# A change to a kernel

A Trainium2 kernel in raw Bass. Each change is traced through the code before it is run; then its result is given, and at the end why.

## The inputs

From the reference program:

~~~python
D_MODEL = 1024
BATCH = 1
SEQ = 512
DEPTH = 2
GRID_W = 64
CTX_LEN = 256
HEAD_DIM = 64
A_HEADS = 8
A_KV_HEADS = 2
B_HEADS = 8
Q_BLOCK = 128
NA_ROWS_MAX = 8
NA_COLS = 16
ROPE_THETA = 10000.0
GLA_HEADS = 4
GLA_DK = D_MODEL // 2
GLA_DV = D_MODEL
GLA_GATE_RANK = 16
GLA_GATE_NORM = 16.0
GLA_CHUNK = 64
N_EXPERTS = 16
EC_CAPACITY = 2
EXPERT_FF = 1024
N_EVEN = (DEPTH + 1) // 2
N_ODD = DEPTH // 2
ATTN_SIZES = (A_HEADS * HEAD_DIM, A_KV_HEADS * HEAD_DIM, A_KV_HEADS * HEAD_DIM, B_HEADS * HEAD_DIM, B_HEADS * HEAD_DIM, B_HEADS * HEAD_DIM)
ATTN_HEADS = (A_HEADS, A_KV_HEADS, A_KV_HEADS, B_HEADS, B_HEADS, B_HEADS)
ATTN_IN = A_HEADS * HEAD_DIM + 2 * A_KV_HEADS * HEAD_DIM + 3 * B_HEADS * HEAD_DIM
ATTN_MIX = (A_HEADS + B_HEADS) * HEAD_DIM
GLA_SIZES = (GLA_DK, GLA_DK, GLA_DV, GLA_DV, GLA_GATE_RANK, GLA_GATE_RANK)
GLA_IN = 2 * GLA_DK + 2 * GLA_DV + 2 * GLA_GATE_RANK
EPS = 1e-6
kernel_name = 'hybrid_gqa_natten_gla_ecmoe_prefix'
~~~

The reference program's inputs, by name, type and shape:

~~~text
x: float32 [1, 512, 1024]
c: float32 [1, 1024]
ctx: float32 [1, 256, 1024]
c_ctx: float32 [1024]
ada_w: float32 [2, 1024, 6144]
ada_b: float32 [2, 6144]
norm1_g: float32 [2, 1024]
norm2_g: float32 [2, 1024]
attn_w_in: float32 [1, 1024, 2304]
attn_w_out: float32 [1, 1024, 1024]
a_q_norm: float32 [1, 64]
a_k_norm: float32 [1, 64]
b_q_norm: float32 [1, 64]
b_k_norm: float32 [1, 64]
na_rpb: float32 [1, 8, 15, 31]
gla_w_in: float32 [1, 1024, 3104]
gla_gk_w_f: float32 [1, 16, 512]
gla_gk_b_f: float32 [1, 512]
gla_gk_w_b: float32 [1, 16, 512]
gla_gk_b_b: float32 [1, 512]
gla_o_norm: float32 [1, 256]
gla_w_out: float32 [1, 1024, 1024]
moe_router: float32 [2, 1024, 16]
moe_w_gate: float32 [2, 16, 1024, 1024]
moe_w_up: float32 [2, 16, 1024, 1024]
moe_w_down: float32 [2, 16, 1024, 1024]
~~~

## The kernel

This version passes the check below. Parts that the changes do not touch are left out, as marked.

~~~python
from collections import namedtuple
from contextlib import ExitStack
# ... lines 3 to 8 stand in the diff
ALU = mybir.AluOpType
ACT = mybir.ActivationFunctionType
X_AXIS = mybir.AxisListType.X
def named(**things):
    return namedtuple("Named", list(things))(**things)
P = 128
D = 1024
KD = D // P
LAT, CTX = 512, 256
TOK = LAT + CTX
LT, CT = LAT // P, CTX // P
TT = LT + CT
# ... lines 21 to 25 left out
E = 16
FF = 1024
CAP_L, CAP_C = 2 * LAT // E, 2 * CTX // E
G_H, G_DK, G_DV, CHUNK = 4, 128, 256, 64
EPS = 1e-6
MASKED = -1e30
BW = 512
SLOTS = 6
# ... lines 34 to 38 left out
def shape_constants():
# ... lines 40 to 48 left out
    cos = np.concatenate([tabs[0][0], tabs[0][0], tabs[1][0], tabs[1][0]], 1)
    sin = np.concatenate([-tabs[0][1], tabs[0][1], -tabs[1][1], tabs[1][1]], 1)
    rope = np.concatenate([cos, sin], 1).reshape(LT, P, 2 * HD).transpose(1, 0, 2)
    out[:, C_ROPE:C_ROPE + LT * P] = rope.reshape(P, LT * P)
    j, i = np.arange(P)[:, None], np.arange(P)[None, :]
# ... lines 54 to 57 left out
    out[:, C_FLIP:] = np.kron(np.eye(2), np.eye(GRID_W)[::-1])
    return out
def build(nc, A, out, stop=None):
    ctx = ExitStack()
    with ctx:
        def sb(name, shape, dt=F32):
            return ctx.enter_context(nc.sbuf_tensor(name, shape, dt))
# ... lines 65 to 71 stand in the diff
        SC = sb("SC", [P, KD, 2])
        SCT = sb("SCT", [P, 2, KD, 2])
        MCOL = sb("MCOL", [P, 2, 48, 2])
        ACOL = sb("ACOL", [P, 2, 2, KD, 2])
        MROW = sb("MROW", [P, 2, D])
        GA = sb("GA", [P, 2, HD])
        GB = sb("GB", [P, 2])
        RW = sb("RW", [P, 2, KD, E])
        ONORM = sb("ONORM", [P, G_DV])
# ... lines 81 to 97 stand in the diff
        ACC = [nc.dram_tensor(f"moe_sum_{l}", ((TOK, LAT)[l], D), F32, kind="Internal").ap() for l in range(2)]
        ACT_CONSTS, POOL_CONSTS = 16 * 4, 16 * 16
        passed = sem("passed")
        plan = [(("ada", 0, c), c) for c in range(4)]
        plan += [(("win", c), c % 2) for c in range(5)]
        plan += [(("ada", l, c), 5) for l in range(2) for c in range(12) if (l, c) > (0, 3)]
        plan += [(("wout", 0, h), s) for h, s in enumerate((2, 5))]
        plan += [(("moe", 0, e, s), s) for e in range(E) for s in range(SLOTS)]
        plan += [(("gla", c), 3 + c % 3) for c in range(6)]
        plan += [(("wout", 1, h), s) for h, s in enumerate((5, 3))]
        plan += [(("moe", 1, e, s), s) for e in range(E) for s in range(SLOTS)]
        place, filled = {}, [0] * SLOTS
        for name, s in plan:
            place[name] = (s, filled[s])
            filled[s] += 1
        slot_full = [sem(f"slot_full{s}") for s in range(SLOTS)]
        slot_free = [sem(f"slot_free{s}") for s in range(SLOTS)]
        consts_loaded, small_loaded = sem("consts_loaded"), sem("small_loaded")
        engine_done = {k: sem(f"phase_done_{k}") for k in ("pe", "dve", "act", "pool")}
        def slot(name, k=KD):
            return RING[:, place[name][0], :].rearrange("p (k n) -> p k n", k=k)
# ... lines 119 to 127 stand in the diff
            return slot_free[place[name][0]]
        def begin(eng, me, n):
            for k, s in engine_done.items():
                if k != me:
                    eng.wait_ge(s, n)
        def end(eng, me):
            eng.drain().then_inc(engine_done[me], 1)
# ... lines 135 to 144 left out
        def dve_after(ins):
            steps["dve"] += 1
            ins.then_inc(dve_step, 1)
            nc.vector.wait_ge(dve_step, steps["dve"])
# ... lines 149 to 156 left out
        def group(tag, *names):
            return named(**{n: sem(f"{n}_{tag}") for n in names})
        def uses(sems, counts):
            sems = sems._asdict()
            out, before = [], {k: 0 for k in sems}
            for c in counts:
                out.append(named(**sems, n=named(**before)))
                before = {k: before[k] + c[k] for k in before}
            return out
        ada_s = group("ada", "product", "rows", "turned", "cols")
        norm_s = dict(zip(((0, 0), (0, 1), (1, 0), (1, 1)), uses(
            group("norm", "sumsq", "inverse", "rstd", "xhat", "turned", "evac_act", "evac_dve", "stored0", "stored1"),
            [dict(sumsq=t, inverse=1, rstd=1, xhat=t, turned=t, evac_act=t, evac_dve=t, stored0=8 * t * w,
                  stored1=8 * t * w) for t, w in ((TT, 0), (TT, 1), (TT, 0), (LT, 1))])))
        prj = group("prj", "product", "squares", "inverse", "rstd", "v_out", "scaled", "stage",
                    "turned", "evac")
        att = group("att", "scores", "biased", "negmax", "probs", "normal", "turned", "evac_act",
                    "evac_dve", "mixed", "evac_mix")
        outp = uses(group("out", "gate_turned", "gate_act", "product", "added"),
# ... lines 176 to 186 stand in the diff
        mg = group("mg", "squares", "inverse", "rstd", "scaled", "turned", "evac")
        block = ctx.enter_context(nc.Block())
        wout_a2 = sem("wout_a2")
        wz_loaded = sem("wz_loaded")
        acc_cleared = [sem(f"moe_sum_cleared{l}") for l in range(2)]
# ... lines 192 to 197 stand in the diff
        ada_at |= {(2, 2 * i + 1): [x] for i, x in enumerate(ada_steps(0, (2, 3, 4, 5)))}
        ada_at |= {(3, 5 * i + 3): [x] for i, x in enumerate(ada_steps(1, range(6)))}
        ADA_ROWS = XR[0:2, 7800:8824]
        V = xr(0, TT, (A_KV + B_H) * HD)
        QK_A = RING[:, 2, 0:5 * TOK].rearrange("p (j t) -> p j t", j=5)
        QK_B = RING[:, 3:5, :].rearrange("p s n -> p (s n)")[:, 0:8 * TOK].rearrange("p (j t) -> p j t", j=8)
        def qk(j, n=1):
            return QK_A[:, j:j + n] if j < 5 else QK_B[:, j - 5:j - 5 + n]
        BIAS = RING[:, 0:2, :].rearrange("p s n -> p (s n)")[:, 0:B_H * NSH * GRID_W]
        BIAS_N = B_H * NSH * GRID_W // BW
        PROB = xr(3840, 3, TOK)
        PROBT = xr(3840 + 3 * TOK, 2, TOK)
        SQ = xr(3840, 2, BW)
        STAGE = xr(3840 + 1024, 2, BW)
        ROT = xr(3840 + 2048, BW)
# ... lines 213 to 248 left out
        def _(sp):
            sp.dma_start(H[:, 0:LT, :], A["x"][0].rearrange("(t p) d -> p t d", p=P)).then_inc(h_loaded, 16)
            def load(name, src, dst=None):
                s, n = place[name]
                if n:
                    sp.wait_ge(slot_free[s], n)
                sp.dma_start(slot(name) if dst is None else dst, src).then_inc(slot_full[s], 16)
            def load_ada(l, c):
                load(("ada", l, c), A["ada_w"][l].rearrange("(p k) n -> p k n", p=P)[:, :, c * BW:(c + 1) * BW])
            def after_phase(n):
                for done in engine_done.values():
                    sp.wait_ge(done, n)
            def load_experts(l, ready):
                w3 = [A[w][l].rearrange("e (p k) n -> p e k n", p=P)
                      for w in ("moe_w_gate", "moe_w_up", "moe_w_down")]
                def half_matrix(s, e):
                    return w3[s // 2][:, bass.ds(e, 1) if not isinstance(e, int) else slice(e, e + 1),
                                      4 * (s % 2):4 * (s % 2) + 4, :].rearrange("p e k n -> p (e k) n")
                for s, wait in ready:
# ... lines 268 to 278 stand in the diff
                     slot(("win", c))[:, :, 0:hi - lo])
            for c in range(2):
                load_ada(0, c)
            sp.dma_start(H[:, LT:TT, :], A["ctx"][0].rearrange("(t p) d -> p t d", p=P)).then_inc(h_loaded, 16)
            for c in range(2, 4):
# ... lines 284 to 292 left out
            sp.wait_ge(bias_copied, 48)
# ... lines 294 to 301 left out
            sp.wait_ge(att.scores, N_A)
# ... lines 303 to 311 left out
            load_experts(0, [(s, {0: lambda: sp.wait_ge(att.biased, B_H * LT),
# ... lines 313 to 323 left out
            sp.dma_start(out.rearrange("(t p) d -> p t d", p=P), H[:, 0:LT, :]).then_inc(out_stored, 16)
            sp.wait_ge(out_stored, 16)
        @block.tensor
        def _(pe):
            mm = nc.tensor.matmul
            def ada(where):
                for what, l, i in ada_at.get(where, ()):
                    if what == "chunk":
# ... lines 332 to 340 left out
                        last.then_inc(ada_s.product, 1)
# ... lines 342 to 376 left out
            def out_projection(l, tiles, MIXT):
# ... lines 378 to 383 left out
                for t in range(tiles):
                    if t >= 2:
                        pe.wait_ge(s.added, s.n.added + t - 1)
# ... lines 387 to 391 left out
                    last.then_inc(s.product, 1)
                pe.drain().then_inc(free(("wout", l, 0)), 1)
                pe.drain().then_inc(free(("wout", l, 1)), 1)
            def route(l, tiles):
# ... lines 396 to 398 left out
                for t in range(tiles):
                    last = nc.tensor.transpose(bank(5 + t // 4)[0:48, (t % 4) * P:(t % 4 + 1) * P],
                                               xr(7300, TT, 48)[:, t, :], ident)
                last.then_inc(s.turned, 1)
                pe.wait_ge(s.packed, s.n.packed + 1)
                n = NSLOT[l]
                for i in range(2):
                    last = nc.tensor.transpose(bank(4)[0:n, 128 + i * E:128 + (i + 1) * E],
                                               STAT[0:E, 96 + i * 96:96 + i * 96 + n], ident[0:E, 0:E])
# ... lines 408 to 456 stand in the diff
            for i in range(6):
                ada((0, i))
            end(pe, "pe")
            begin(pe, "pe", 1)
            norm_turn(0, 0, TT)
# ... lines 462 to 476 left out
            for u, (c, t) in enumerate(units):
# ... lines 478 to 486 left out
                last.then_inc(prj.product, 1)
# ... lines 488 to 494 left out
            def attend(first, N):
                for i in range(first, N + 3):
                    if i < N:
# ... lines 498 to 505 left out
                        mm(bank(b0 + 1)[:, 0:CTX], q, key[:, LAT:TOK], start=True, stop=True).then_inc(att.scores, 1)
# ... lines 507 to 565 left out
            for c in range(2):
                wait_full(pe, ("gla", c))
                for j in range(G_H):
                    for lo, hi in ((0, LAT), (LAT, TOK))[:1 + c]:
# ... lines 570 to 573 left out
                        last.then_inc(gp.product, 1)
                pe.drain().then_inc(free(("gla", c)), 1)
            for lo, hi in ((0, LAT), (LAT, TOK)):
# ... lines 577 to 579 left out
                last.then_inc(gp.product, 1)
            for c in range(2, 6):
                wait_full(pe, ("gla", c))
                for t in range(TT if c < 4 else LT):
# ... lines 584 to 587 left out
                    last.then_inc(gp.product, 1)
# ... lines 589 to 675 left out
        def _(dve):
            v = nc.vector
            def ada(where):
                for what, l, i in ada_at.get(where, ()):
                    if what == "turn":
                        dve.wait_ge(ada_s.turned, 6 * l + i + 1)
                        v.tensor_tensor(MCOL[:, l, i * KD:(i + 1) * KD, :],
                                        bank(7)[:, 0:16].rearrange("p (k w) -> p k w", w=2),
                                        VCOL[:, l, i * KD:(i + 1) * KD].unsqueeze(2).to_broadcast([P, KD, 2]),
                                        ALU.add).then_inc(ada_s.cols, 1)
                        if i in (1, 4):
                            dve.wait_ge(ada_s.cols, 6 * l + i + 1)
                            at = 48 + KD * (i // 3)
# ... lines 689 to 691 left out
            def norm(l, w, tiles):
# ... lines 693 to 695 left out
                v.reciprocal(STAT[:, 8:8 + tiles], MSR[:, 0:tiles]).then_inc(s.inverse, 1)
                dve.wait_ge(s.rstd, s.n.rstd + 1)
                for t in range(tiles + 1):
                    if t < tiles:
                        v.tensor_scalar(xhat[:, t, :], H[:, t, :], MSR[:, t:t + 1], None, ALU.mult).then_inc(s.xhat, 1)
# ... lines 701 to 710 left out
            def residual(l, tiles):
# ... lines 712 to 716 left out
                for t in range(tiles):
                    dve.wait_ge(s.product, s.n.product + t + 1)
# ... lines 719 to 721 left out
                    v.engine_nop().then_inc(s.added, 1)
            def route(l, tiles):
# ... lines 724 to 732 left out
                v.tensor_tensor(lg[:, 0:tiles], ps, small[:, 0:tiles].unsqueeze(2).to_broadcast([P, tiles, E]),
                                ALU.subtract).then_inc(s.shifted, 1)
# ... lines 735 to 741 left out
                v.engine_nop().then_inc(s.aff, 1)
# ... lines 743 to 751 left out
                pack = STAT[0:E, 96:288]
                dve_after(v.tensor_copy(pack[:, 0:CAP_L], idx[0:E, :]))
                dve_after(v.tensor_copy(pack[:, 96:96 + CAP_L], work[0:E, :]))
                if tiles > LT:
                    dve_after(v.tensor_scalar(pack[:, CAP_L:96], idx[32:48, 0:CAP_C], float(LAT), None, ALU.add))
                    dve_after(v.tensor_copy(pack[:, 96 + CAP_L:192], work[32:48, 0:CAP_C]))
                v.engine_nop().then_inc(s.packed, 1)
                dve.wait_ge(s.routed, s.n.routed + 1)
                n = NSLOT[l]
                dve_after(v.memset(IDXT[:, :], 0))
                dve_after(v.tensor_copy(IDXT[0:n, 0:E], bank(4)[0:n, 128:128 + E]))
# ... lines 763 to 795 stand in the diff
                    dve.wait_ge((s.readback0, s.readback1)[t % 2], s.n.readback0 + 16 * (t // 2 + 1))
                    b = buf[:, t % 2, :]
                    dve_after(v.tensor_tensor(b, b, MROW[:, 0 if t < LT else 1, :], ALU.mult))
                    v.tensor_tensor(H[:, t, :], H[:, t, :], b, ALU.add).then_inc(s.added, 1)
            dve.wait_ge(cond_exp, 1)
            cv = VCOL[:, 0, 64:80].rearrange("p (w k) -> p k w", w=2)
            dve_after(v.tensor_scalar(SCT[:, 1], SCT[:, 0], 1.0, None, ALU.add))
            dve_after(v.reciprocal(SCT[:, 0], SCT[:, 1]))
            v.tensor_tensor(SC[:, :, :], SCT[:, 0], cv, ALU.mult).then_inc(cond_ready, 1)
            dve.wait_ge(consts_loaded, ACT_CONSTS)
            dve.wait_ge(small_loaded, POOL_CONSTS)
            v.tensor_scalar(GA[:, 0, :], GA[:, 0, :], HD ** -0.5, None, ALU.mult)
            v.tensor_scalar(GB[:, 0:1], GB[:, 0:1], HD ** -0.5, None, ALU.mult)
# ... lines 809 to 815 left out
            for u, (c, t) in enumerate([(c, t) for c in range(5) for t in range(TT)]):
                if c == 4:
                    dve.wait_ge(prj.product, u + 1)
                    v.engine_nop().then_inc(prj.scaled, 1)
# ... lines 820 to 867 left out
                v.engine_nop().then_inc(prj.stage, 1)
# ... lines 869 to 871 left out
            def softmax(first, N):
                nbias = 0
                for i in range(first, N + 3):
                    if i < N:
# ... lines 876 to 879 left out
                        if u.biased:
                            nbias += 1
                            lo = (u.head * NSH + (ROWS - 2 - 2 * u.t)) * GRID_W
                            v.tensor_tensor(bank(b0), bank(b0), BIAS[:, lo:lo + LAT], ALU.add).then_inc(att.biased, 1)
# ... lines 884 to 890 left out
                    if first <= j < N:
# ... lines 892 to 895 left out
                        v.tensor_scalar(pr, pr, SM[:, 9:10], None, ALU.mult).then_inc(att.normal, 1)
# ... lines 897 to 900 left out
                    if first <= j < N:
# ... lines 902 to 904 left out
                        v.tensor_copy(PROBT[:, j % 2, LAT:TOK], bank(5)[:, 0:CTX]).then_inc(att.evac_dve, 1)
            softmax(0, N_A)
            for i in range(0, BIAS_N, 2):
                dve.wait_ge(bias_flipped, i + 1)
                v.tensor_copy(BIAS[:, i * BW:(i + 1) * BW], bank(i % 4)).then_inc(bias_evac_dve, 1)
# ... lines 910 to 930 left out
            for i, (d, j) in enumerate(gates):
                dve.wait_ge(gp.gate_abs, i + 1)
                bcol = VCOL[:, 1, 80 + 4 * d + j:81 + 4 * d + j]
                v.tensor_scalar(GTMP, bank(4 + 2 * (i % 2), 2)[:, 0:TOK], bcol, 0.0, ALU.add, ALU.min).then_inc(gp.gate_x, 1)
# ... lines 935 to 944 left out
                v.engine_nop().then_inc(gp.cum, 1)
# ... lines 946 to 950 left out
            for h in range(G_H):
                for d in range(2):
# ... lines 953 to 963 left out
                    for eo in range(2):
                        sl = slice(eo * CHUNK, (eo + 1) * CHUNK)
                        last = v.tensor_tensor(qz4[:, :, eo, sl], q4[:, :, sl], e4[:, :, sl], ALU.mult)
                        dve_after(last)
                    v.engine_nop().then_inc(gs.qdec, 1)
# ... lines 969 to 972 left out
                    v.tensor_tensor(L.TMP[:, LAT:TOK], cum[:, cx:cx + 1].to_broadcast([P, CTX]), cum[:, LAT:TOK],
                                    ALU.subtract).then_inc(gs.diff, 1)
                    dve.wait_ge(gs.e_neg, n + 1)
                    v.tensor_tensor(L.KI, L.KI, GK[:, h, 0:LAT], ALU.mult).then_inc(gs.kinv, 1)
                    dve.wait_ge(gs.e_diff, n + 1)
                    v.tensor_tensor(L.KS, L.TMP, GK[:, h, :], ALU.mult).then_inc(gs.kst, 1)
                for d in range(2):
# ... lines 980 to 988 left out
                    v.engine_nop().then_inc(gs.a_out, 1)
                for i in range(2 * LT):
                    for d in range(2):
                        L = lanes[d]
                        if i < 2 * LT - 1:
# ... lines 994 to 999 left out
                            v.scalar_tensor_tensor(out=L.S[:, (i + 1) % 2, :], in0=L.S[:, i % 2, :],
                                                   scalar=L.DEC[:, c:c + 1], in1=bank(4 * d + 2)[:, 256:512],
                                                   op0=ALU.mult, op1=ALU.add).then_inc(gs.state, 1)
                        if i % 2:
# ... lines 1004 to 1008 left out
                            first = (i < LT)
                            if first:
                                v.tensor_copy(o, ob).then_inc(gs.o_out, 1)
                            else:
                                dve.wait_ge(gs.o_out, k - 1)
                                v.tensor_tensor(o, o, ob, ALU.add).then_inc(gs.o_out, 1)
# ... lines 1015 to 1021 left out
            for t in range(LT):
# ... lines 1023 to 1025 left out
                v.tensor_tensor(GO[:, t, :], GO[:, t, :], OG[:, t, :], ALU.mult).then_inc(mg.scaled, 1)
# ... lines 1027 to 1038 left out
        def _(act):
            a = nc.scalar.activation
            def ada(where):
                for what, l, i in ada_at.get(where, ()):
                    if what == "chunk":
                        act.wait_ge(ada_s.product, 12 * l + i + 1)
                        if i % 2 == 0 and (l, i) != (0, 0):
                            act.wait_ge(ada_s.turned, 6 * l + i // 2)
                        a(ADA_ROWS[:, (i % 2) * BW:(i % 2 + 1) * BW], bank(7)[0:2, :], ACT.Copy).then_inc(ada_s.rows, 1)
            def norm(l, w, tiles):
                s = norm_s[(l, w)]
                for t in range(tiles):
                    act_after(a(sq_junk, H[:, t, :], ACT.Square, accum_out=STAT[:, 304 + t:305 + t]))
                    act.drain().then_inc(s.sumsq, 1)
                act.wait_ge(s.inverse, s.n.inverse + 1)
                a(MSR[:, 0:tiles], STAT[:, 8:8 + tiles], ACT.Sqrt).then_inc(s.rstd, 1)
                for u in range(tiles):
                    act.wait_ge(s.turned, s.n.turned + u + 1)
                    st = 0 if u < LT else 1
                    for k in range(4):
                        last = a(UT[:, k, u * P:(u + 1) * P], bank(2 * (u % 2))[:, k * P:(k + 1) * P], ACT.Identity,
                                 bias=MCOL[:, l, 3 * w * KD + k, st:st + 1], scale=ACOL[:, l, w, k, st:st + 1])
# ... lines 1061 to 1089 stand in the diff
                    eng.dma_start(VCOL[:, l, at:at + KD * n].rearrange("p (v k) -> p v k", k=KD),
                                  src.rearrange("(v p k) -> p v k", p=P, k=KD)).then_inc(
                                      vec_loaded if at >= 64 else consts_loaded, 16)
            vectors(act, 0, ((64, A["c"][0]), (72, A["c_ctx"])))
            act.dma_start(CONST[:, :], A["shape_constants"]).then_inc(consts_loaded, 16)
# ... lines 1095 to 1121 left out
            for u, (c, t) in enumerate(act_units):
                b = bank(u % 4)
                act.wait_ge(prj.product, u + 1)
# ... lines 1125 to 1128 left out
                if c == 1:
                    a(V[:, t, 0:P], b[:, P:2 * P], ACT.Copy).then_inc(prj.v_out, 1)
                elif c == 3:
                    a(V[:, t, P:P + 256], b[:, 256:512], ACT.Copy).then_inc(prj.v_out, 1)
                elif c == 4:
                    a(V[:, t, P + 256:P + 512], b[:, 0:256], ACT.Copy).then_inc(prj.v_out, 1)
# ... lines 1135 to 1145 left out
            def exponentials(first, N):
                for i in range(first, N + 3):
# ... lines 1148 to 1157 left out
                    if first <= j < N:
# ... lines 1159 to 1161 left out
                        if heads[j].t < LT:
                            a(PROBT[:, j % 2, 0:LAT], bank(4), ACT.Copy).then_inc(att.evac_act, 1)
# ... lines 1164 to 1166 left out
                    if first <= j < N:
                        u = heads[j]
                        act.wait_ge(att.mixed, j + 1)
                        a(UT[u.base:u.base + HD, u.mix, u.t * P:(u.t + 1) * P], bank(6)[u.base:u.base + HD, 0:P],
                          ACT.Copy).then_inc(att.evac_mix, 1)
            exponentials(0, N_A)
            for i in range(1, BIAS_N, 2):
                act.wait_ge(bias_flipped, i + 1)
                a(BIAS[:, i * BW:(i + 1) * BW], bank(i % 4), ACT.Copy).then_inc(bias_evac_act, 1)
# ... lines 1176 to 1179 left out
            a(by_slice(MROW[:, 0, :]), bank(4, 2).rearrange("p (k x) -> p k x", k=KD), ACT.Copy).then_inc(outp[0].gate_act, 1)
# ... lines 1181 to 1204 left out
            def out_bank():
                act.wait_ge(gp.product, n_out + 1)
                return bank(n_out % 4)
            for c in range(2):
                for j in range(G_H):
                    if c == 0:
                        a(GQ[:, j, :], out_bank(), ACT.Copy, scale=G_DK ** -0.5).then_inc(gp.evac_act, 1)
                        n_out += 1
                    else:
                        for lo, hi in ((0, LAT), (LAT, TOK)):
                            a(GK[:, j, lo:hi], out_bank()[:, 0:hi - lo], ACT.Copy).then_inc(gp.evac_act, 1)
                            n_out += 1
            for lo, hi in ((0, LAT), (LAT, TOK)):
                a(ZT[:, lo:hi], out_bank()[0:48, 0:hi - lo], ACT.Copy).then_inc(gp.evac_act, 1)
                n_out += 1
            for c in range(2, 4):
                for t in range(TT):
                    a(GV[:, t, (c - 2) * BW:(c - 1) * BW], out_bank(), ACT.Copy).then_inc(gp.evac_act, 1)
                    n_out += 1
            for c in range(4, 6):
                for t in range(LT):
                    a(OG[:, t, (c - 4) * BW:(c - 3) * BW], out_bank(), ACT.Silu).then_inc(gp.evac_act, 1)
                    n_out += 1
            for i, (d, j) in enumerate(gates):
# ... lines 1229 to 1232 left out
                a(GLN, bank(4 + 2 * (i % 2), 2)[:, 0:TOK], ACT.Abs, bias=bcol).then_inc(gp.gate_abs, 1)
# ... lines 1234 to 1239 left out
            for h in range(G_H):
# ... lines 1241 to 1251 left out
                for d in range(2):
                    L = lanes[d]
                    act.wait_ge(gs.kturned, 2 * h + d + 1)
                    a(L.KS, bank(4 * d, 2)[:, 0:TOK], ACT.Copy).then_inc(gs.kst_out, 1)
            end(act, "act")
            begin(act, "act", 11)
            for t in range(LT):
                for h in range(G_H):
                    a(xr(9216, G_DV), GO[:, t, h * G_DV:(h + 1) * G_DV], ACT.Square,
                      accum_out=STAT[:, 4 * t + h:4 * t + h + 1]).then_inc(mg.squares, 1)
                    act.wait_ge(mg.squares, 4 * t + h + 1)
            act.wait_ge(mg.inverse, 1)
            a(STAT[:, 0:16], STAT[:, 32:48], ACT.Sqrt).then_inc(mg.rstd, 1)
# ... lines 1265 to 1273 left out
            a(by_slice(MROW[:, 0, :]), bank(4, 2).rearrange("p (k x) -> p k x", k=KD), ACT.Copy).then_inc(outp[1].gate_act, 1)
# ... lines 1275 to 1283 left out
        def _(pool):
# ... lines 1285 to 1297 left out
            for at, src in ((80, A["gla_gk_b_f"]), (84, A["gla_gk_b_b"])):
                pool.dma_start(VCOL[:, 1, at:at + 4], src[0].rearrange("(j p) -> p j", p=P), allow_slow_non_contiguous=True).then_inc(small_loaded, 16)
# ... lines 1300 to 1307 left out
            def store_rows(l, tiles):
                s = norm_s[(l, 1)]
                for t in range(tiles):
                    pool.wait_ge(s.xhat, s.n.xhat + t + 1)
                    pool.dma_start(XH[l][t * P:(t + 1) * P, :], xhat[:, t, :]).then_inc((s.stored0, s.stored1)[t % 2], 16)
                pool.wait_ge(s.stored0, s.n.stored0 + 16 * ((tiles + 1) // 2))
# ... lines 1314 to 1346 stand in the diff
                buf = xr(0, 2, D)
                for t in range(tiles):
                    if t >= 2:
                        pool.wait_ge(s.added, s.n.added + t - 1)
                    pool.dma_start(buf[:, t % 2, :], ACC[l][t * P:(t + 1) * P, :]).then_inc((s.readback0, s.readback1)[t % 2], 16)
# ... lines 1352 to 1411 left out
~~~

## The check

Each version is built for the chip and then run in the instruction-level simulator with its race detector on. The run must end, and the outputs must be finite and agree with the reference within bounds. A version can fail by a data race, a semaphore race, a deadlock, NaN or inf, wrong values, a read of memory that it has not written, or a refusal by the build. The simulator fills memory that was never written with NaN and refuses most reads of bytes that still belong to an earlier tile.

## Change 1, to the kernel above

~~~diff
--- before.py
+++ after.py
@@ -3,6 +3,8 @@
 import numpy as np
 import concourse.bass as bass
 from concourse import mybir
+F32R = mybir.dt.float32r
+WBUF = 3
 F32 = mybir.dt.float32
 U32 = mybir.dt.uint32
 I32 = mybir.dt.int32
@@ -65,7 +67,6 @@
         def sem(name):
             return ctx.enter_context(nc.semaphore(name))
         H = sb("H", [P, TT, D])
-        UT = sb("UT", [P, KD, TOK])
         RING = sb("RING", [P, SLOTS, SLOT])
         CONST = sb("CONST", [P, C_ALL])
         VCOL = sb("VCOL", [P, 2, 88])
@@ -81,17 +82,9 @@
         GKW = sb("GKW", [48, G_H * G_DK])
         WZ = sb("WZ", [P, KD, 48])
         STAT = sb("STAT", [P, 320])
-        XR = sb("XR", [P, 9984])
         PS = ctx.enter_context(nc.psum_tensor("PS", [P, 8 * BW], F32))
         def bank(b, n=1):
             return PS[:, b * BW:(b + n) * BW]
-        def xr(at, *shape):
-            n = int(np.prod(shape))
-            assert at + n <= 9984
-            v = XR[:, at:at + n]
-            return v if len(shape) == 1 else v.rearrange(
-                "p (a b) -> p a b" if len(shape) == 2 else "p (a b c) -> p a b c",
-                **dict(zip("abc", shape)))
         ident = CONST[:, C_ID:C_ID + P]
         RPB = nc.dram_tensor("rpb_scratch", (96 + B_H * DR * DC + 96,), F32, kind="Internal").ap()
         XH = [nc.dram_tensor(f"xhat_{l}", ((TOK, LAT)[l], D), F32, kind="Internal").ap() for l in range(2)]
@@ -119,9 +112,23 @@
         def wait_full(eng, name):
             s, n = place[name]
             eng.wait_ge(slot_full[s], 16 * (n + 1))
-        GATE, UP, DOWN = 1, 3, 5
-        def wait_product(eng, l, matrix, e):
-            eng.wait_ge(slot_free[matrix], e + (place[("moe", l, 0, matrix)][1] + 1))
+        GU, DN = 16, 8
+        def first_slice(e):
+            return e * (GU + DN) - DN if not isinstance(e, int) else max(0, e * (GU + DN) - DN)
+        def slices(e):
+            last = isinstance(e, int) and e == E
+            first = isinstance(e, int) and e == 0
+            gu = [] if last else [(i, i // 4, i % 4, e) for i in range(GU)]
+            dn = [] if first else [(i, i // 4, i % 4, e - 1) for i in range(GU, GU + DN)]
+            return [(x - (GU if last else 0), *rest) for x, *rest in gu + dn]
+        def buffer_of(e, i):
+            return (first_slice(e) + i) % WBUF if isinstance(e, int) else (first_slice(1) + i) % WBUF
+        def parts_done(e, i):
+            if isinstance(e, int):
+                g = first_slice(e) + i
+                return g - g // 4 + (0 if g % 4 == 3 else 1)
+            g = first_slice(1) + i
+            return (e - 1) * 18 + g - g // 4 + (0 if g % 4 == 3 else 1)
         def apart(eng):
             eng.sem_inc(passed, 1)
         def free(name):
@@ -176,11 +183,12 @@
                     [dict(gate_turned=1, gate_act=1, product=t, added=t) for t in (TT, LT)])
         routing = ("logits", "shifted", "exps", "aff", "turned", "packed", "routed", "gate_turned", "gate_act")
         rt = uses(group("route", *routing), [dict.fromkeys(routing, 1)] * 2)
-        once = ("silu", "hidden", "h_turned", "routes", "idx_next")
-        ahead = ("x_turned", "xt_act", "xt_dve", "ht_act", "ht_dve", "y_act", "y_dve")
-        moe = uses(group("moe", "zeroed", "gathered", "scattered", "readback0", "readback1", "added", *once, *ahead),
+        once = ("silu", "hidden", "h_turned", "routes", "idx_next", "ht_high", "ht_low", "y_act", "y_dve")
+        ahead = ("x_turned", "xt_act", "xt_dve", "xt_high", "xt_low")
+        moe = uses(group("moe", "zeroed", "gathered", "scattered", "readback0", "readback1", "added", *once, *ahead,
+                         "padded", "high", "low", "used"),
                    [dict(zeroed=1, gathered=16 * (E + 1), scattered=16 * (E + 1), readback0=8 * t, readback1=8 * t,
-                         added=t, **dict.fromkeys(once, E), **dict.fromkeys(ahead, E + 1)) for t in (TT, LT)])
+                         added=t, padded=1, high=24 * E, low=18 * E, used=24 * E, **dict.fromkeys(once, E), **dict.fromkeys(ahead, E + 1)) for t in (TT, LT)])
         gp = group("gp", "product", "evac_act", "z_out", "gate_x", "gate_abs", "gate_exp", "gate_ln", "cum", "raw")
         gs = group("gs", "e_pos", "e_neg", "diff", "e_diff", "qdec", "kinv", "kst", "kturned", "kst_out",
                    "s0", "s0_out", "a_done", "a_out", "upd", "state", "o_done", "o_out")
@@ -192,6 +200,21 @@
         IDXT, GATET = sb("IDXT", [96, E + 1], I32), sb("GATET", [96, E])
         IDXG, IDXS, GCUR = sb("IDXG", [96, 1], I32), sb("IDXS", [96, 1], I32), sb("GCUR", [96, 1])
         NSLOT = [CAP_L + CAP_C, CAP_L]
+        NPAD = CAP_L + CAP_C
+        with ExitStack() as shared:
+            UT = shared.enter_context(nc.sbuf_tensor("UT", [P, KD, TOK], F32))
+            XR = shared.enter_context(nc.sbuf_tensor("XR", [P, 9984], F32))
+        WSPLIT = sb("WSPLIT", [P, WBUF, 2, D], F32R)
+        sb("XR_below", [P, 9984 - 4 * KD * NPAD])
+        XSPLIT = sb("XSPLIT", [P, 2, KD, NPAD], F32R)
+        HSPLIT = sb("HSPLIT", [P, 2, KD, NPAD], F32R)
+        def xr(at, *shape):
+            n = int(np.prod(shape))
+            assert at + n <= 9984
+            v = XR[:, at:at + n]
+            return v if len(shape) == 1 else v.rearrange(
+                "p (a b) -> p a b" if len(shape) == 2 else "p (a b c) -> p a b c",
+                **dict(zip("abc", shape)))
         def ada_steps(l, vectors):
             return [x for v in vectors for x in (("chunk", l, 2 * v), ("chunk", l, 2 * v + 1), ("turn", l, v))]
         ada_at = {(0, i): [x] for i, x in enumerate(ada_steps(0, (0, 1)))}
@@ -268,11 +291,16 @@
                     wait()
                     sp.wait_ge(slot_free[s], place[("moe", l, 0, s)][1])
                     sp.dma_start(RING[:, s, :].rearrange("p (k n) -> p k n", k=4), half_matrix(s, 0)).then_inc(slot_full[s], 16)
-                with sp.Fori(1, E) as e:
-                    for s in range(SLOTS):
+                def refill(slots, e):
+                    for s in slots:
                         sp.wait_ge(slot_free[s], e + place[("moe", l, 0, s)][1])
                         sp.dma_start(RING[:, s, :].rearrange("p (k n) -> p k n", k=4), half_matrix(s, e)
                                      ).then_inc(slot_full[s], 16)
+                refill(range(4), 1)
+                with sp.Fori(2, E) as e:
+                    refill(range(4), e)
+                    refill(range(4, 6), e - 1)
+                refill(range(4, 6), E - 1)
             def load_win(c):
                 lo, hi = c * BW, min((c + 1) * BW, ATTN_IN)
                 load(("win", c), A["attn_w_in"][0].rearrange("(p k) n -> p k n", p=P)[:, :, lo:hi],
@@ -408,49 +436,54 @@
                 last.then_inc(s.routed, 1)
             def experts(l):
                 s, n = moe[l], NSLOT[l]
-                XG, XT, HID, HT = xr(0, D), xr(1024, KD, 96), xr(1792, D), xr(2816, KD, 96)
+                XG, HID = xr(0, D), xr(1792, D)
                 def turn_rows(src, done):
                     for k in range(KD):
                         last = nc.tensor.transpose(bank(6 + k // 4)[:, (k % 4) * P:(k % 4) * P + n],
                                                    src[0:n, k::KD], ident[0:n, 0:n])
                     last.then_inc(done, 1)
+                def product(e, i, sl, k, first, out, X):
+                    if k == 3:
+                        pe.wait_ge(slot_free[sl], place[("moe", l, 0, sl)][1] + 1 + (e if sl < 4 else e - 1))
+                    else:
+                        pe.wait_ge(s.low, s.n.low + parts_done(e, i))
+                    w, kk = WSPLIT[:, buffer_of(e, i)], (sl % 2) * 4 + k
+                    for x_part, w_part in ((0, 0), (0, 1), (1, 0)):
+                        for nn in range(2):
+                            last = mm(bank(out + nn)[0:NPAD, :], X[:, x_part, kk, :], w[:, w_part, nn * BW:(nn + 1) * BW],
+                                      start=(kk == 0 and x_part + w_part == 0), stop=(kk == KD - 1 and x_part == 1))
+                    last.then_inc(s.used, 1)
+                def step(e):
+                    first, final = isinstance(e, int) and e == 0, isinstance(e, int) and e == E
+                    for i, sl, k, _ in slices(e):
+                        if sl == 0 and k == 0:
+                            pe.wait_ge(s.xt_low, s.n.xt_low + e + 1)
+                        if sl == 2 and k == 0:
+                            pe.wait_ge(s.gathered, s.n.gathered + e * 16 + 32)
+                            if not first:
+                                pe.wait_ge(s.ht_low, s.n.ht_low + e)
+                            apart(pe)
+                            turn_rows(XG, s.x_turned)
+                        if sl == 4 and k == 0:
+                            pe.wait_ge(s.ht_low, s.n.ht_low + e)
+                            if not (isinstance(e, int) and e == 1):
+                                pe.wait_ge(s.y_act, s.n.y_act + e - 1)
+                                pe.wait_ge(s.y_dve, s.n.y_dve + e - 1)
+                        product(e, i, sl, k, first, (0, 2, 4)[sl // 2], XSPLIT if sl < 4 else HSPLIT)
+                    if not final:
+                        pe.wait_ge(s.hidden, s.n.hidden + e + 1)
+                        pe.wait_ge(s.xt_act, s.n.xt_act + e + 2)
+                        pe.wait_ge(s.xt_dve, s.n.xt_dve + e + 2)
+                        apart(pe)
+                        turn_rows(HID, s.h_turned)
                 pe.wait_ge(s.gathered, s.n.gathered + 16)
                 turn_rows(XG, s.x_turned)
-                with pe.Fori(0, E) as e:
-                    pe.wait_ge(s.xt_act, s.n.xt_act + e + 1)
-                    pe.wait_ge(s.xt_dve, s.n.xt_dve + e + 1)
-                    for sl in range(4):
-                        pe.wait_ge(slot_full[sl], e * 16 + 16 * (place[("moe", l, 0, sl)][1] + 1))
-                        w = RING[:, sl, :].rearrange("p (k n) -> p k n", k=4)
-                        for k in range(4):
-                            for nn in range(2):
-                                last = mm(bank(2 * (sl // 2) + nn)[0:n, :], XT[:, (sl % 2) * 4 + k, 0:n],
-                                          w[:, k, nn * BW:(nn + 1) * BW], start=(sl % 2 == 0 and k == 0),
-                                          stop=(sl % 2 == 1 and k == 3))
-                        last.then_inc(slot_free[sl], 1)
-                    pe.wait_ge(s.gathered, s.n.gathered + e * 16 + 32)
-                    pe.wait_ge(s.ht_act, s.n.ht_act + e + 1)
-                    pe.wait_ge(s.ht_dve, s.n.ht_dve + e + 1)
-                    apart(pe)
-                    turn_rows(XG, s.x_turned)
-                    pe.wait_ge(s.hidden, s.n.hidden + e + 1)
-                    pe.wait_ge(s.xt_act, s.n.xt_act + e + 2)
-                    pe.wait_ge(s.xt_dve, s.n.xt_dve + e + 2)
-                    apart(pe)
-                    turn_rows(HID, s.h_turned)
-                    pe.wait_ge(s.ht_act, s.n.ht_act + e + 2)
-                    pe.wait_ge(s.ht_dve, s.n.ht_dve + e + 2)
-                    pe.wait_ge(s.y_act, s.n.y_act + e + 1)
-                    pe.wait_ge(s.y_dve, s.n.y_dve + e + 1)
-                    for sl in range(4, 6):
-                        pe.wait_ge(slot_full[sl], e * 16 + 16 * (place[("moe", l, 0, sl)][1] + 1))
-                        w = RING[:, sl, :].rearrange("p (k n) -> p k n", k=4)
-                        for k in range(4):
-                            for nn in range(2):
-                                last = mm(bank(4 + nn)[0:n, :], HT[:, (sl - 4) * 4 + k, 0:n],
-                                          w[:, k, nn * BW:(nn + 1) * BW], start=(sl == 4 and k == 0),
-                                          stop=(sl == 5 and k == 3))
-                        last.then_inc(slot_free[sl], 1)
+                pe.wait_ge(s.padded, s.n.padded + 1)
+                step(0)
+                step(1)
+                with pe.Fori(2, E) as e:
+                    step(e)
+                step(E)
             pe.wait_ge(consts_loaded, ACT_CONSTS)
             pe.wait_ge(small_loaded, POOL_CONSTS)
             pe.wait_ge(cond_ready, 1)
@@ -763,33 +796,65 @@
                 dve_after(v.tensor_copy(GATET[0:n, :], bank(4)[0:n, 128 + E:128 + 2 * E]))
             def experts(l):
                 s, n = moe[l], NSLOT[l]
-                XT, HID, HT = xr(1024, KD, 96), xr(1792, D), xr(2816, KD, 96)
+                XT, HID = xr(1024, KD, NPAD), xr(1792, D)
                 SIL, Y = xr(3584, D), xr(4608, D)
-                ZERO = xr(5700, D)
-                v.memset(ZERO, 0.0).then_inc(s.zeroed, 1)
-                v.memset(STAT[:, 296:297], 0.0).then_inc(s.ht_dve, 1)
-                v.memset(STAT[:, 297:298], 0.0).then_inc(s.y_dve, 1)
-                def modulate():
+                dve_after(v.memset(Y, 0.0))
+                v.engine_nop().then_inc(s.zeroed, 1)
+                if n < NPAD:
+                    zeros = Y[:, 0:KD * (NPAD - n)].rearrange("p (k t) -> p k t", k=KD)
+                    v.tensor_copy(XT[:, :, n:], zeros)
+                    for part in range(2):
+                        dve_after(v.tensor_copy(HSPLIT[:, part, :, n:], zeros))
+                v.engine_nop().then_inc(s.padded, 1)
+                def modulate(e):
+                    dve.wait_ge(s.x_turned, s.n.x_turned + e + 1)
                     for k in range(4, KD):
                         b = bank(7)[:, (k - 4) * P:(k - 4) * P + n]
                         for st, lo, hi in ((0, 0, CAP_L), (1, CAP_L, n))[:1 if n == CAP_L else 2]:
                             last = v.tensor_scalar(XT[:, k, lo:hi], b[:, lo:hi], ACOL[:, l, 1, k, st:st + 1],
                                                    MCOL[:, l, 3 * KD + k, st:st + 1], ALU.mult, ALU.add)
                     last.then_inc(s.xt_dve, 1)
-                dve.wait_ge(s.x_turned, s.n.x_turned + 1)
-                modulate()
-                with dve.Fori(0, E) as e:
-                    dve.wait_ge(s.silu, s.n.silu + e + 1)
-                    wait_product(dve, l, UP, e)
-                    v.tensor_tensor(HID[0:n], SIL[0:n], bank(2, 2)[0:n], ALU.mult).then_inc(s.hidden, 1)
-                    dve.wait_ge(s.x_turned, s.n.x_turned + e + 2)
-                    modulate()
-                    dve.wait_ge(s.h_turned, s.n.h_turned + e + 1)
-                    v.tensor_copy(HT[:, 4:8, 0:n], bank(7).rearrange("p (k t) -> p k t", t=P)[:, :, 0:n]
-                                  ).then_inc(s.ht_dve, 1)
+                def lower_rows(e):
+                    dve.wait_ge(s.xt_high, s.n.xt_high + e + 1)
+                    v.tensor_tensor(XSPLIT[:, 1], XT, XSPLIT[:, 0].bitcast(F32), ALU.subtract).then_inc(s.xt_low, 1)
+                def lower_hidden(e):
+                    dve.wait_ge(s.ht_high, s.n.ht_high + e + 1)
+                    v.tensor_tensor(HSPLIT[:, 1, :, 0:n], bank(6, 2).rearrange("p (k t) -> p k t", t=P)[:, :, 0:n],
+                                    HSPLIT[:, 0, :, 0:n].bitcast(F32), ALU.subtract).then_inc(s.ht_low, 1)
+                def weigh(e):
                     dve.wait_ge(s.routes, s.n.routes + e + 1)
-                    wait_product(dve, l, DOWN, e)
+                    dve.wait_ge(s.used, s.n.used + first_slice(e + 2))
                     v.tensor_scalar(Y[0:n, BW:D], bank(5)[0:n], GCUR[0:n, :], None, ALU.mult).then_inc(s.y_dve, 1)
+                def step(e):
+                    first, final = isinstance(e, int) and e == 0, isinstance(e, int) and e == E
+                    second = isinstance(e, int) and e == 1
+                    if final:
+                        lower_hidden(e - 1)
+                        weigh(e - 2)
+                    for i, sl, k, _ in slices(e):
+                        dve.wait_ge(s.high, s.n.high + first_slice(e) + i + 1)
+                        w = WSPLIT[:, buffer_of(e, i)]
+                        v.tensor_tensor(w[:, 1], RING[:, sl, k * D:(k + 1) * D], w[:, 0].bitcast(F32), ALU.subtract
+                                        ).then_inc(slot_free[sl] if k == 3 else s.low, 1)
+                        if i == 3 and not first and not final:
+                            lower_hidden(e - 1)
+                            if not second:
+                                weigh(e - 2)
+                        if i == 11:
+                            modulate(e + 1)
+                        if i == (GU - 1 if first else GU + 2):
+                            dve.wait_ge(s.silu, s.n.silu + e + 1)
+                            dve.wait_ge(s.used, s.n.used + first_slice(e) + GU)
+                            v.tensor_tensor(HID[0:n], SIL[0:n], bank(2, 2)[0:n], ALU.mult).then_inc(s.hidden, 1)
+                            lower_rows(e + 1)
+                modulate(0)
+                lower_rows(0)
+                step(0)
+                step(1)
+                with dve.Fori(2, E) as e:
+                    step(e)
+                step(E)
+                weigh(E - 1)
                 buf = xr(0, 2, D)
                 dve.wait_ge(rt[l].gate_act, rt[l].n.gate_act + 1)
                 for t in range(TT if l == 0 else LT):
@@ -1061,29 +1126,63 @@
                     last.then_inc(s.evac_act, 1)
             def experts(l):
                 s, n = moe[l], NSLOT[l]
-                XT, HT, SIL, Y = xr(1024, KD, 96), xr(2816, KD, 96), xr(3584, D), xr(4608, D)
-                a(STAT[:, 298:299], STAT[:, 304:305], ACT.Copy).then_inc(s.ht_act, 1)
-                a(STAT[:, 299:300], STAT[:, 304:305], ACT.Copy).then_inc(s.y_act, 1)
-                def modulate():
+                XT, SIL, Y = xr(1024, KD, NPAD), xr(3584, D), xr(4608, D)
+                def modulate(e):
+                    act.wait_ge(s.x_turned, s.n.x_turned + e + 1)
                     for k in range(4):
                         b = bank(6)[:, k * P:k * P + n]
                         for st, lo, hi in ((0, 0, CAP_L), (1, CAP_L, n))[:1 if n == CAP_L else 2]:
                             last = a(XT[:, k, lo:hi], b[:, lo:hi], ACT.Identity, bias=MCOL[:, l, 3 * KD + k, st:st + 1],
                                      scale=ACOL[:, l, 1, k, st:st + 1])
                     last.then_inc(s.xt_act, 1)
-                act.wait_ge(s.x_turned, s.n.x_turned + 1)
-                modulate()
-                with act.Fori(0, E) as e:
-                    wait_product(act, l, GATE, e)
-                    a(SIL[0:n], bank(0, 2)[0:n], ACT.Silu).then_inc(s.silu, 1)
-                    act.wait_ge(s.x_turned, s.n.x_turned + e + 2)
-                    modulate()
+                def higher_rows(e):
+                    act.wait_ge(s.xt_act, s.n.xt_act + e + 1)
+                    act.wait_ge(s.xt_dve, s.n.xt_dve + e + 1)
+                    a(XSPLIT[:, 0], XT, ACT.Copy).then_inc(s.xt_high, 1)
+                def higher_hidden(e):
                     act.wait_ge(s.h_turned, s.n.h_turned + e + 1)
-                    a(HT[:, 0:4, 0:n], bank(6).rearrange("p (k t) -> p k t", t=P)[:, :, 0:n], ACT.Copy
-                      ).then_inc(s.ht_act, 1)
+                    a(HSPLIT[:, 0, :, 0:n], bank(6, 2).rearrange("p (k t) -> p k t", t=P)[:, :, 0:n], ACT.Copy
+                      ).then_inc(s.ht_high, 1)
+                def weigh(e):
                     act.wait_ge(s.routes, s.n.routes + e + 1)
-                    wait_product(act, l, DOWN, e)
+                    act.wait_ge(s.used, s.n.used + first_slice(e + 2))
                     a(Y[0:n, 0:BW], bank(4)[0:n], ACT.Copy, scale=GCUR[0:n, :]).then_inc(s.y_act, 1)
+                def step(e):
+                    first, final = isinstance(e, int) and e == 0, isinstance(e, int) and e == E
+                    second = isinstance(e, int) and e == 1
+                    if final:
+                        higher_hidden(e - 1)
+                        weigh(e - 2)
+                    for i, sl, k, owner in slices(e):
+                        if k == 0:
+                            act.wait_ge(slot_full[sl], (owner + place[("moe", l, 0, sl)][1] + 1) * 16)
+                        if not first or i >= WBUF:
+                            act.wait_ge(s.used, s.n.used + first_slice(e) + i + 1 - WBUF)
+                        a(WSPLIT[:, buffer_of(e, i), 0], RING[:, sl, k * D:(k + 1) * D], ACT.Copy).then_inc(s.high, 1)
+                        if i == 3 and not first and not final:
+                            higher_hidden(e - 1)
+                            if not second:
+                                weigh(e - 2)
+                        if i == 10:
+                            act.wait_ge(s.used, s.n.used + first_slice(e) + GU // 2)
+                            if not first:
+                                act.wait_ge(s.hidden, s.n.hidden + e)
+                            a(SIL[0:n], bank(0, 2)[0:n], ACT.Silu).then_inc(s.silu, 1)
+                        if i == 11:
+                            modulate(e + 1)
+                        if i == (GU - 1 if first else GU + 2):
+                            act.wait_ge(s.used, s.n.used + first_slice(e) + GU)
+                            higher_rows(e + 1)
+                modulate(0)
+                if n < NPAD:
+                    act.wait_ge(s.padded, s.n.padded + 1)
+                higher_rows(0)
+                step(0)
+                step(1)
+                with act.Fori(2, E) as e:
+                    step(e)
+                step(E)
+                weigh(E - 1)
             def vectors(eng, l, what):
                 for at, src in what:
                     n = int(np.prod(src.shape)) // D
@@ -1314,33 +1413,42 @@
                 pool.wait_ge(s.stored1, s.n.stored1 + 16 * (tiles // 2))
             def experts(l):
                 s, n = moe[l], NSLOT[l]
-                XG, Y, ZERO = xr(0, D), xr(4608, D), xr(5700, D)
+                XG, Y = xr(0, D), xr(4608, D)
                 tiles = TT if l == 0 else LT
+                def gather(e):
+                    pool.wait_ge(s.x_turned, s.n.x_turned + e)
+                    pool.wait_ge(s.gathered, s.n.gathered + e * 16)
+                    g.tensor_copy(IDXG[0:n, :], IDXT[0:n, bass.ds(e, 1)]).then_inc(s.idx_next, 1)
+                    pool.wait_ge(s.idx_next, s.n.idx_next + e)
+                    apart(pool)
+                    pool.indirect_dma_start(XG[0:n, :], None, XH[l], bass.IndirectOffsetOnAxis(IDXG[0:n, 0:1], 0)
+                                            ).then_inc(s.gathered, 16)
+                def scatter(e):
+                    pool.wait_ge(s.scattered, s.n.scattered + e * 16 + 16)
+                    g.tensor_copy(IDXS[0:n, :], IDXT[0:n, bass.ds(e, 1)])
+                    g.tensor_copy(GCUR[0:n, :], GATET[0:n, bass.ds(e, 1)]).then_inc(s.routes, 1)
+                    pool.wait_ge(s.routes, s.n.routes + e + 1)
+                    pool.wait_ge(s.y_act, s.n.y_act + e + 1)
+                    pool.wait_ge(s.y_dve, s.n.y_dve + e + 1)
+                    apart(pool)
+                    pool.indirect_dma_start(ACC[l], bass.IndirectOffsetOnAxis(IDXS[0:n, 0:1], 0), Y[0:n, :], None,
+                                            compute_op=ALU.add).then_inc(s.scattered, 16)
                 pool_after(g.tensor_copy(IDXG[0:n, :], IDXT[0:n, 0:1]))
                 pool.indirect_dma_start(XG[0:n, :], None, XH[l], bass.IndirectOffsetOnAxis(IDXG[0:n, 0:1], 0)
                                         ).then_inc(s.gathered, 16)
                 pool.wait_ge(s.zeroed, s.n.zeroed + 1)
                 for t in range(tiles):
-                    pool.dma_start(ACC[l][t * P:(t + 1) * P, :], ZERO
+                    pool.dma_start(ACC[l][t * P:(t + 1) * P, :], Y
                                    ).then_inc(acc_cleared[l] if t < tiles - 1 else s.scattered, 16)
+                gather(1)
                 pool.wait_ge(acc_cleared[l], 16 * (tiles - 1))
-                with pool.Fori(0, E) as e:
-                    pool.wait_ge(s.x_turned, s.n.x_turned + e + 1)
-                    pool.wait_ge(s.gathered, s.n.gathered + e * 16 + 16)
-                    g.tensor_copy(IDXG[0:n, :], IDXT[0:n, bass.ds(e + 1, 1)]).then_inc(s.idx_next, 1)
-                    pool.wait_ge(s.idx_next, s.n.idx_next + e + 1)
-                    apart(pool)
-                    pool.indirect_dma_start(XG[0:n, :], None, XH[l], bass.IndirectOffsetOnAxis(IDXG[0:n, 0:1], 0)
-                                            ).then_inc(s.gathered, 16)
-                    pool.wait_ge(s.scattered, s.n.scattered + e * 16 + 16)
-                    g.tensor_copy(IDXS[0:n, :], IDXT[0:n, bass.ds(e, 1)])
-                    g.tensor_copy(GCUR[0:n, :], GATET[0:n, bass.ds(e, 1)]).then_inc(s.routes, 1)
-                    pool.wait_ge(s.routes, s.n.routes + e + 1)
-                    pool.wait_ge(s.y_act, s.n.y_act + e + 2)
-                    pool.wait_ge(s.y_dve, s.n.y_dve + e + 2)
-                    apart(pool)
-                    pool.indirect_dma_start(ACC[l], bass.IndirectOffsetOnAxis(IDXS[0:n, 0:1], 0), Y[0:n, :], None,
-                                            compute_op=ALU.add).then_inc(s.scattered, 16)
+                pool.wait_ge(s.scattered, s.n.scattered + 16)
+                gather(2)
+                with pool.Fori(2, E) as e:
+                    gather(e + 1)
+                    scatter(e - 2)
+                for e in (E - 2, E - 1):
+                    scatter(e)
                 pool.wait_ge(s.scattered, s.n.scattered + 16 * (E + 1))
                 pool.wait_ge(s.gathered, s.n.gathered + 16 * (E + 1))
                 pool.wait_ge(s.h_turned, s.n.h_turned + E)
~~~

### Trace

1. The hunks, in order.
- Constants: F32R and WBUF = 3.
- UT and XR leave the first allocation list and come back inside `with ExitStack() as shared`. WSPLIT, XR_below, XSPLIT and HSPLIT follow.
- `wait_product` goes. `first_slice`, `slices`, `buffer_of` and `parts_done` arrive.
- The moe group gains padded, high, low, used, ht_high/ht_low and xt_high/xt_low, and loses ht_act/ht_dve.
- SP: the refill order is skewed.
- PE: three products per weight slice, with the down product one step late.
- DVE: lower parts, and slot_free increments.
- ACT: upper parts, silu and weighing.
- Pool: gathers run ahead, scatters run two behind, and Y supplies the zeros.

2. Space. UT is 8·768·4 = 24576 B, and WSPLIT is 3·2·1024·4 = 24576 B. XR is 9984 words. XR_below is 9984−3072 = 6912 words, and XSPLIT and HSPLIT have 1536 each, so the sum is again 9984. Nothing grows. XSPLIT lies at XR words 6912 to 8447 and HSPLIT at 8448 to 9983. The expert views end with Y at 5632, below both. The router's 7300 view and ADA_ROWS are used before this stage in the printed order. The full list of waits between them is partly left out.

3. Operands. The matmul takes XSPLIT[:, x_part, kk, :] as [128, 96] and WSPLIT as [128, 512], both F32R. The output is 96 partitions of one 2 KiB bank, within the one-bank rule of the Trainium skill's PSUM page. DVE subtractions have at most one PSUM input: bank(6, 2) against an SBUF part. Pool touches only SBUF. The skill gives no fp32r rule against these shapes.

4. Accumulation flags. `start=(kk == 0 and x_part + w_part == 0)` is issued once for each nn, so once per bank. The other parts of kk 0 and all of kk 1..7 add. `stop` falls at kk 7, x_part 1. Gate uses banks 0,1; up 2,3; down 4,5; transposes 6,7. No group's start clears another's bits.

5. Slice numbering. `first_slice(0)` = 0, (1) = 16, (2) = 40, (15) = 352, (16) = 376. Step 0 has 16 slices (0..15), step 1 has 24 (16..39), step 15 has 352..375. Step 16 has only the 8 down slices, 376..383. The total is 16 + 15·24 + 8 = 384, which agrees with `used=24 * E`. In the loop, `buffer_of` uses (16+i)%3; since 24 is a multiple of 3 this is right for every e.

6. Does `parts_done` match the low increments? Slices with k == 3 increment slot_free instead. g = 0 gives 1, g = 3 gives 3, g = 4 gives 4, g = 383 gives 383−95 = 288 = 18·16. The loop form adds 18 per step. For k == 3, PE waits for place+1+e (sl<4) or place+e (sl 4,5, expert e−1), which is DVE's count after that expert. These agree.

7. Refill. SP loads expert 0 in all slots, then slots 0..3 of expert 1. The trip e = 2 takes 0..3 of expert 2, then 4,5 of expert 1. The trip 15 takes 15 and 14, and the tail takes 4,5 of 15. DVE frees slots in the same order, and its read of a slice follows `s.high`, so ACT's read is also over. No cycle and no early overwrite.

8. WSPLIT reuse. ACT waits used >= first_slice(e)+i+1−3 before buffer g%3 is written. At g = 3 that is used >= 1, meaning slice 0's matmuls are complete. DVE writes part 1 only after high, so it inherits the same order. Covered.

9. Rows and hidden. At i = 8 PE waits gathered and ht_low >= e before banks 6,7 are written. `lower_hidden(e-1)` runs at DVE i = 3, so that wait is reachable. XSPLIT is rewritten after used >= first+16, when gate and up are done. SIL waits hidden >= e. HID is turned after `hidden` and xt_act/xt_dve >= e+2. HSPLIT for e−1 is written at ACT i = 3, when used >= first+1 shows the down product of e−2 complete. For layer 1, the pads of XT and HSPLIT are zeroed under `padded`.

10. Pool. gather(1) needs x_turned 1, gather(2) needs 2. The trip e = 2 runs gather(3), which needs x_turned 3 from PE step 1, then scatter(0). routes 1 lets weigh(0) go at step 2, i = 3, and PE asks for y 1 only at i = 16. Trip 15 runs gather(16), whose IDXT column is zero by memset, and scatter(13). Y's zeros are read by the clearing DMAs, and the first scatter's `routes` follows acc_cleared and scattered >= 16, so weighing cannot overwrite them early.

11. Weighing. `dve.wait_ge(s.used, s.n.used + first_slice(e + 2))`, and ACT has the same. weigh(0) waits 40, the end of step 1, which contains the down product of expert 0. weigh(13) at step 15 waits first_slice(15) = 352, met. weigh(14) in step 16 waits first_slice(16) = 376, met when step 15 ends.

12. What does the last one wait for? After `step(E)` stands `weigh(E - 1)`, so e+2 = 17. The argument is an int, and `max(0, e * (GU + DN) - DN)` gives 17·24−8 = 400. Step 5 counts 384 increments of used in layer 0, because step 16 has no gate or up slices. `last.then_inc(s.used, 1)` in `product` is the only printed increment, once per slice. Layer 0 starts from n.used = 0, so 400 is short by 16.

13. Can layer 1 supply the missing 16? Its products need layer 1's weights, norm and routing. ACT and DVE are both in weigh(15), so neither finishes this stage. Pool issued routes 16 in scatter(15) and then waits y_act >= 16 and y_dve >= 16. Its final `pool.wait_ge(s.scattered, s.n.scattered + 16 * (E + 1))` is also unmet. PE has ended its expert products, and its next norm transposes need xhat from the blocked DVE. No engine can raise used, so the stop is permanent.

14. Weighing the findings. The copies, buffers, banks and counts of the earlier steps close by their waits. The wait for 400 against 384 is certain on every schedule, at the end of layer 0's experts. A builder rule on fp32r or an ordering in the unprinted lines could strike earlier, but nothing printed shows one. The forecast is a hang in weigh(15) on ACT and DVE.

Verdict before the run: it deadlocks (chance of passing: 3 in 100).

### Result

The version deadlocked.

~~~text
DeadlockException: Deadlock detected!
simulate(): machine quiescent with 7 timeline(s) still parked — deadlock:
  Core 0: PE waits for DVE, DVE waits for PE.
  The program has branches, so an instruction said to be still to come may never run.
  Core 0: PE is stuck at I-3895 (EventSemaphore, just after kernel.py:453): phase_done_dve (Sem116) is 6 and must be >= 7. DVE I-7933 (Drain, just after kernel.py:864) would add 1, but comes 14 instructions after I-7907, where DVE is stuck; 8 more instructions would add to it.
  Core 0: DVE is stuck at I-7907 (TensorScalarPtr, kernel.py:827): used_moe (Sem201) is 384 and must be >= 400. PE I-4948 (Matmult, kernel.py:453) would add 1, but comes 871 instructions after I-3895, where PE is stuck; 71 more instructions would add to it.
  Core 0: SP is stuck at I-216 (DMACopy, kernel.py:278): slot_free3 (Sem110) is 17 and must be >= 18. PE I-3999 (Drain, just before kernel.py:605) would add 1, but comes 91 instructions after I-3895, where PE is stuck; 5 more instructions would add to it.
  Core 0: PL is stuck at I-11352 (EventSemaphore, just before kernel.py:1434): y_act_moe (Sem191) is 15 and must be >= 16. ACT I-10521 (Activation, kernel.py:1149) would add 1, but ACT is stuck at it; 3 more instructions would add to it.
  Core 0: ACT is stuck at I-10521 (Activation, kernel.py:1149): used_moe (Sem201) is 384 and must be >= 400. PE I-4948 (Matmult, kernel.py:453) would add 1, but comes 871 instructions after I-3895, where PE is stuck; 71 more instructions would add to it.
~~~

## Trying a fix

Step 12 found this fault. ACT and DVE are stuck in `weigh(E - 1)`: `used_moe` is 384 and must be 400, because `first_slice(17)` counts gate and up slices of a step that does not exist. The helper has to stop at `E * (GU + DN)`, which cures both engines.

~~~diff
--- before.py
+++ after.py
@@ -115,5 +115,5 @@
         GU, DN = 16, 8
         def first_slice(e):
-            return e * (GU + DN) - DN if not isinstance(e, int) else max(0, e * (GU + DN) - DN)
+            return e * (GU + DN) - DN if not isinstance(e, int) else min(E * (GU + DN), max(0, e * (GU + DN) - DN))
         def slices(e):
             last = isinstance(e, int) and e == E
~~~

The last wait becomes 384, exactly the increments that one layer makes, so it still follows the final down product. Arguments 0 to 16 give at most 376 and keep their values, and the loop form is untouched. No space or count changes. The remaining risk is a second fault in layer 1, with its padded 64 slots and base of 384, which the hang kept from running; its printed counts close. Chance of passing: 82 in 100.

The patched version passed the check.

The pass confirms that 384 is a reachable last target and that layer 1's experts run with the same counts; it was not run on a chip. The patch cures the fault and gives up nothing: the last down product is still awaited. One phrase needs correcting: "of a step that does not exist". Step 16 exists as `step(E)`; it has only its 8 down slices, and the 16 gate and up slices are absent.

## Why change 1 failed

A wait for at least a count can pass only if the program can reach that count; a total derived from uniform steps does not hold for a shortened epilogue. This follows from the code's arithmetic: `slices` drops the gate and up slices for `e == E`, while `first_slice` clamped only from below. Before the change, `wait_product` counted one `slot_free` increment per expert, with no tail to miscount. A chip would hang too (not run): the Trainium skill's page on hangs names an unsatisfiable semaphore wait as a cause.

The trace in hindsight. Step 12 decided it, with the total from step 5, and step 13's closed circle holds too. The message adds that PE parks at the end of the phase, ahead of layer 1's work. The result settles step 14's doubt about an earlier builder refusal over fp32r or an ordering fault in the unprinted lines, since the run reached the end of layer 0's experts. Step 2 leaned partly on left-out waits for the shared space. Layer 1's expert stage was not run in the failing version. The patched version ran it, with the buffers, banks and slice counts unchanged.

To carry over. When a skewed pipeline turns an index helper into a semaphore target, evaluate it at the largest argument of the epilogue and compare it with the total number of increments, especially where the last step is shorter than the others.
